# A change to a kernel

A Trainium2 kernel in raw Bass. Each change is traced through the code before it is run; then its result is given, and at the end why.

## The inputs

From the reference program:

~~~python
D_MODEL = 1024
BATCH = 1
SEQ = 512
DEPTH = 2
DEC_BATCH = 1
DEC_SEQ = 64
PAST_LEN = 1024
CHUNK = 64
HEAD_DIM = 64
A_HEADS = 4
A_WIDTH = A_HEADS * HEAD_DIM
A_BAND_CHUNKS = 8
A_WINDOW = A_BAND_CHUNKS * CHUNK
REL_MAX = 128
REL_SIZE = REL_MAX + CHUNK
B_HEADS = 8
B_WIDTH = B_HEADS * HEAD_DIM
Q_BLOCK = 128
C_GROUPS = 4
C_GROUP_W = 64
C_WIDTH = C_GROUPS * C_GROUP_W
C_CHUNK = 128
N_BRANCH = 3
P_TOTAL = 3 * A_WIDTH + 3 * B_WIDTH + B_HEADS + 2 * C_WIDTH + N_BRANCH * D_MODEL
D_FF = 2752
FFN_RES = 0.5
N_MOD = 9
RMS_EPS = 1e-6
NEG_INF = -1e30
FORGET_BIAS_INIT = 3.0
kernel_name = "hybrid_streaming_encoder_step"
_drawn_inputs = setup_inputs
def setup_inputs(seed: int = 0) -> dict:
    key = jax.random.key(seed)
    ks = jax.random.split(key, 26)
    def nrm(k, shape, s=1.0):
        return jax.random.normal(k, shape, jnp.float32) * s
    a_rows = min(A_WINDOW, PAST_LEN)
    return {
        "x_prompt": nrm(ks[0], (BATCH, SEQ, D_MODEL)),
        "x_sample": nrm(ks[1], (DEC_BATCH, DEC_SEQ, D_MODEL)),
        "c_prompt": nrm(ks[2], (BATCH, D_MODEL)),
        "c_sample": nrm(ks[3], (DEC_BATCH, D_MODEL)),
        "cache_a_k": nrm(ks[4], (DEPTH, DEC_BATCH, a_rows, A_HEADS, HEAD_DIM)),
        "cache_a_v": nrm(ks[5], (DEPTH, DEC_BATCH, a_rows, A_HEADS, HEAD_DIM)),
        "cache_b_k": nrm(ks[6], (DEPTH, DEC_BATCH, PAST_LEN, B_HEADS, HEAD_DIM)),
        "cache_b_v": nrm(ks[7], (DEPTH, DEC_BATCH, PAST_LEN, B_HEADS, HEAD_DIM)),
        "cache_b_logf": jax.nn.log_sigmoid(FORGET_BIAS_INIT + nrm(ks[8], (DEPTH, DEC_BATCH, PAST_LEN, B_HEADS))),
        "w_ada": nrm(ks[9], (DEPTH, D_MODEL, N_MOD * D_MODEL), 0.5 * D_MODEL ** -0.5),
        "b_ada": nrm(ks[10], (DEPTH, N_MOD * D_MODEL), 0.02),
        "norm_g": 1.0 + nrm(ks[11], (DEPTH, 6, D_MODEL), 0.01),
        "ffn_w1": nrm(ks[12], (DEPTH, 2, D_MODEL, 2 * D_FF), D_MODEL ** -0.5),
        "ffn_w2": nrm(ks[13], (DEPTH, 2, D_FF, D_MODEL), D_FF ** -0.5),
        "w_in": nrm(ks[14], (DEPTH, D_MODEL, P_TOTAL), D_MODEL ** -0.5),
        "b_forget": FORGET_BIAS_INIT + nrm(ks[15], (DEPTH, B_HEADS), 0.1),
        "b_gate": nrm(ks[16], (DEPTH, N_BRANCH * D_MODEL), 0.02),
        "a_rel_bias": nrm(ks[17], (DEPTH, A_HEADS, REL_SIZE), 0.5),
        "c_vnorm_g": 1.0 + nrm(ks[18], (DEPTH, C_WIDTH), 0.01),
        "c_spatial_w": nrm(ks[19], (DEPTH, C_GROUPS, C_CHUNK, C_CHUNK), C_CHUNK ** -0.5),
        "c_spatial_b": 1.0 + nrm(ks[20], (DEPTH, C_GROUPS, C_CHUNK), 0.1),
        "w_br_a": nrm(ks[21], (DEPTH, A_WIDTH, D_MODEL), A_WIDTH ** -0.5),
        "w_br_b": nrm(ks[22], (DEPTH, B_WIDTH, D_MODEL), B_WIDTH ** -0.5),
        "w_br_c": nrm(ks[23], (DEPTH, C_WIDTH, D_MODEL), C_WIDTH ** -0.5),
        "w_out": nrm(ks[24], (DEPTH, D_MODEL, D_MODEL), D_MODEL ** -0.5),
    }
def setup_inputs(seed=0):
    import zlib
    import numpy as np
    out = dict(_drawn_inputs(seed))
    spreads = {}
    factors = {'cache_b_logf': 46.388,
     'norm_g': 5.156,
     'b_gate': 8.0,
     'a_rel_bias': 3.011,
     'c_vnorm_g': 22.884,
     'cache_b_v': 3.444,
     'b_forget': 4.128}
    for name, (base, spread) in spreads.items():
        noise = np.random.default_rng([zlib.crc32(name.encode()), seed]).standard_normal(out[name].shape)
        drawn = base * np.exp(spread * noise) if base else spread * noise
        out[name] = jnp.asarray(drawn.astype(out[name].dtype))
    for name, factor in factors.items():
        out[name] = (out[name] * factor).astype(out[name].dtype)
    return out
~~~

## The kernel

This version passes the check below. Parts that the changes do not touch are left out, as marked.

~~~python
import numpy as np
import concourse.bass as bass
from concourse import mybir
F32 = mybir.dt.float32
F32R = mybir.dt.float32r
ACT = mybir.ActivationFunctionType
ALU = mybir.AluOpType
AXX = mybir.AxisListType.X
P = 128
D_MODEL = 1024
SEQ = 512
DEC = 64
TOK = SEQ + DEC
HALF = TOK // 2
DEPTH = 2
PAST = 1024
A_WIN = 512
HD = 64
A_HEADS, B_HEADS = 4, 8
CHUNK = 64
REL_MAX = 128
C_GROUPS = 4
D_FF = 2752
KD = D_MODEL // P
KF = -(-D_FF // P)
N_MOD = 9
N_ADA = N_MOD * KD
NT = 5
EPS = 1e-6
NEG = -1e30
FAR = 3e38
A_PAIRS, B_PAIRS = A_HEADS // 2, B_HEADS // 2
# ... lines 33 to 39 stand in the diff
EST, VAR, R1 = range(3)
SHIFT, TOTAL_P, INVERSE = range(3)
NCONST, NMASK = 2, 3
IDENT, ONES = range(NCONST)
TRI_GT, CAUSAL, TRI_LE = range(NMASK)
SH = 2
# ... lines 46 to 53 left out
TAIL = D_FF - (KF - 1) * P
# ... lines 55 to 64 left out
def running(counts):
    at, base = [0] * (len(counts[0]) - 1), {}
    for name, *n in counts:
        base[name] = tuple(at)
        at = [x + y for x, y in zip(at, n)]
    return base, tuple(at)
# ... lines 71 to 81 left out
def f2_count(l, ab, o):
    inside = [u for u in range(KD) if f2_tiles(u)[-1] % CHUNK_TILES != CHUNK_TILES - 1]
    return (2 * l + (ab == "b")) * len(inside) + sum(u <= o for u in inside)
# ... lines 85 to 94 left out
PIECES = (F2_PIECES, OUT_PIECES, F2_PIECES)
PIECE_AT = (0, len(F2_PIECES), len(F2_PIECES) + len(OUT_PIECES))
N_PIECES = sum(len(x) for x in PIECES)
# ... lines 98 to 101 left out
H_GROUPS = ((0, 1), (1, 2), (2, 4), (4, 6), (6, 8))
OUT_H = ((0, 4), (4, 6), (6, 8))
def pieces(j, b=None):
    want = BOTH if b is None else (b,)
    return [p for p, (_, halves) in enumerate(PIECES[j]) if halves == want]
# ... lines 107 to 112 left out
def columns(b):
    return slice(b * HALF, (b + 1) * HALF)
def moving(b):
    return columns(0) if b == 0 else slice(HALF, TOK + SH)
def spans(halves):
    all_spans = [(0, 0, slice(0, HALF)), (1, 0, slice(HALF, SEQ)), (1, 1, slice(SEQ, TOK))]
    return [s for s in all_spans if s[0] in halves]
# ... lines 120 to 123 left out
class Signal:
    def __init__(self, nc, name, per_layer, slots=0, step=1):
        self.sem = nc.alloc_semaphore(name)
        self.per_layer, self.slots, self.step = per_layer, slots, step
    def done(self, l, n):
        return (l * self.per_layer + n + 1) * self.step + self.slots
    def free(self, l, n):
# ... lines 131 to 136 stand in the diff
WORK = HEAD_WORK + (1, 1, 1, 1) * (TWINS - 1)
HEAD_UNITS = (0, 0, 0, 0, 1, 1, 1, 2)
def stage_work(st):
    n = STAGE_ENDS[st] - (STAGE_ENDS[st - 1] if st else LEAD)
    out = list(WORK)
    for at in (11, 19, 23, 15, 5, 3, 2, 22, 18, 14, 10, 7, 6):
        if sum(out) > n:
            out[at] -= 1
    assert sum(out) == n and min(out) >= 0, (st, n, out)
    return out
def taken_at(st, part):
    done, end = STAGE_ENDS[st - 1] if st else LEAD, st * TRI + (part + 1) * KD
    for step, n in enumerate(stage_work(st)):
        done += n
        if done >= end:
            at = step - len(HEAD_WORK)
            unit = HEAD_UNITS[step] if at < 0 else 2 + 2 * (at // 4) + (0, 1, 1, 2)[at % 4]
            return min(UNITS - 1, unit + (part == 1))
def unit_shape(u, cached):
    hh, i = UNIT[u]
    if i < 4:
        return hh, i, P, P * (i + 1), i + 1, [(0, P * (i + 1))]
# ... lines 159 to 172 stand in the diff
        n = int(np.prod(shape[1:])) * 4
        if at is None and n >= ALIGN * SLOTS:
            arena[0] = (arena[0] + ALIGN - 1) // ALIGN * ALIGN
        if at is None:
            at = arena[0]
            arena[0] += (n + 31) // 32 * 32
# ... lines 179 to 197 left out
    mask = sb("mask", [P, NMASK, P], at=ada_at)
# ... lines 199 to 201 left out
    const = sb("const", [P, NCONST, P])
# ... lines 203 to 211 left out
    row = sb("row", [P, 3, PROBS])
# ... lines 213 to 233 left out
    SC = PAST + DEC
    at = [att]
    def sa(name, shape, keep=True):
        t = sb(name, shape, at=at[0])
        if keep:
            at[0] += int(np.prod(shape[1:])) * 4
        return t
# ... lines 241 to 248 stand in the diff
    w_mix = sb("w_mix", [P, C_GROUPS, P], at=sp_at + NT * 1024)
    c_gain = sb("c_gain", [P, 256], at=sp_at + NT * 1024 + 2048)
    cache_k = sa("cache_k", [P, PAST])
    cache_v = sa("cache_v", [P, 8, P])
    q_st = sa("q_stage", [P, TOK])
    k_st = sa("k_stage", [P, TOK])
    v_st = sa("v_stage", [P, TOK])
    nxt = sa("next", [P, 3, TOK])
    v_tok = sa("v_tok", [P, NT, P])
    cache_f = sa("cache_f", [P, 8, B_HEADS])
    later_f = sa("later_f", [P, 8, B_HEADS])
    earlier_f = sa("earlier_f", [P, 4, B_HEADS])
    c_mix = sa("c_mix", [P, 2, TOK])
    logf = sa("logf", [P, NT, B_HEADS])
    b_forget = sa("b_forget", [P, B_HEADS])
    own_decay = sa("own_decay", [P, 2, P])
    b_gate = sa("b_gate", [P, 3, KD])
    assert at[0] <= nc.sbuf_usable_end
    ps = nc.alloc_psum_tensor("ps", [P, 8, 512], F32)
    pair = [ps[:, 2 * p:2 * p + 2, 0:HALF] for p in range(4)]
    sum_y = [ps[:, bank, 0:HALF] for bank in (4, 7)]
    def shifted(p):
        return ps[:, 2 * p + 1, HALF:HALF + SH]
    ada_ps = ps[:, 6, 0:ADA_COLS]
    ada_turn = ps[:, 7, 0:ADA_COLS]
    start_ps = ps[:, 5:7, 0:HALF]
    first_ps = ps[:, 7, 0:ADA_COLS]
    first_turn = [ps[:, 7, ADA_COLS:2 * ADA_COLS], ps[:, 1, 0:ADA_COLS]]
# ... lines 277 to 284 stand in the diff
    S = lambda *a, **k: Signal(nc, *a, **k)
    raw_full = [S(f"raw_full{s}", 0, step=16) for s in range(SLOTS)]
    hi_ready = S("hi_ready", 0)
    lo_ready = S("lo_ready", 0)
    chunk_done = S("chunk_done", 0)
    acc_free = [S(f"acc_free{s}", GROUP_N[s], 1) for s in (0, 1)]
    first_full = [S(f"first_full{s}", 0, step=16) for s in range(4)]
    first_used = S("first_used", 0)
    ada_full = [S(f"ada_full{s}", 0, step=16) for s in (0, 1)]
# ... lines 294 to 331 left out
    tail_in = S("tail_in", 2, step=32)
# ... lines 333 to 335 left out
    cond_in = S("cond_in", 0, step=16)
    h_in = S("h_in", 0, step=16)
    start_in = S("start_in", 0, step=16)
    small_in = S("small_in", 0, step=16)
    roll_out = S("roll_out", 2, step=16)
    mix_in = S("mix_in", 7, step=16)
# ... lines 342 to 352 left out
    vc_ready = S("vc_ready", 1)
    mixed = S("mixed", 1)
    mix_ready = S("mix_ready", 1)
    strip_in = S("strip_in", A_PAIRS, step=16)
    ck_in = S("ck_in", NP - 1, step=16)
# ... lines 358 to 364 stand in the diff
    k_staged = S("k_staged", NP)
    v_staged = S("v_staged", NP)
    v_turned = S("v_turned", NP)
    v_ready = S("v_ready", NP)
    scores_ready = S("scores_ready", NSEG)
    scores_taken = S("scores_taken", NSEG, 2)
    exp_ready = S("exp_ready", NP * UNITS)
    norm_ready = S("norm_ready", NP * UNITS)
    prob_turned = S("prob_turned", NP * UNITS, PROBS)
    prob_t_ready = S("prob_t_ready", NP * UNITS, 1)
    o_summed = S("o_summed", NP * TWINS, 1)
    o_high = S("o_high", NP * TWINS + 2)
    o_taken = S("o_taken", NP * TWINS + 2, 1)
    oc_made = S("oc_made", 2)
    branch_done = S("branch_done", 2 * KD)
    out_kv = S("out_kv", 2 * NP, step=16)
    kv_free = S("kv_free", NP, 1)
    out_small = S("out_small", 2, step=16)
    out_h = S("out_h", 0, step=16)
    def x_index(n, b, k):
        return (n * 2 + b) * KD + k
    def h_index(j, b, k):
        return (j * 2 + b) * len(H_GROUPS) + next(i for i, (k0, k1) in enumerate(H_GROUPS) if k0 <= k < k1)
    def shifts(l, n):
        at = (l * N_MOD + 3 * n) * KD
# ... lines 390 to 398 left out
    def _(sp):
        sp.dma_start(cond[:, :, :], ins["cond"]).then_inc(cond_in.sem, 16)
        sp.dma_start(h[:, :, :], ins["x"]).then_inc(h_in.sem, 16)
        for name, dst in (("const", const[:, :, :]), ("b_ada", ada_all[:, :, :])):
# ... lines 403 to 412 left out
        def mixer_inputs(l):
# ... lines 414 to 418 left out
            sp.dma_start(mask[:, :, :], ins["mask"]).then_inc(mix_in.sem, 16)
            sp.dma_start(b_gate[:, :, :].rearrange("p a b -> p (a b)"), row_of("b_gate", l)).then_inc(mix_in.sem, 16)
            sp.dma_start(cache_k[:, :], row_of("ck_b", l * B_PAIRS)).then_inc(first_ck_in.sem, 16)
            sp.dma_start(cache_v[:, :, :].rearrange("p t n -> p (t n)"), row_of("cv_b", l * B_PAIRS)
                         ).then_inc(first_cv_in.sem, 16)
        def load(l, ph, i, src, index):
# ... lines 425 to 427 left out
            sp.dma_start(w_in[:, c % SLOTS, :], src[index:index + 1, :, :].rearrange("a p n -> p (a n)")
# ... lines 429 to 434 left out
        for l in range(DEPTH):
# ... lines 436 to 439 left out
            for name, out in (("cache_a_k", "roll_k"), ("cache_a_v", "roll_v")):
                sp.dma_start(outs[out][l:l + 1, :, :], ins[name][l:l + 1, DEC:A_WIN, :]).then_inc(roll_out.sem, 16)
# ... lines 442 to 461 left out
        for b in BOTH:
            for k0, k1 in OUT_H:
                sp.wait_ge(h_ready.sem, h_ready.done(DEPTH - 1, h_index(2, b, k1 - 1)))
                sp.dma_start(outs["h"][:, k0:k1, columns(b)], h[:, k0:k1, columns(b)]).then_inc(out_h.sem, 16)
    @block.tensor
    def _(pe):
        credits(pe, [prob_turned, o_summed])
        mm, turn_in = nc.tensor.matmul, nc.tensor.transpose
        def split_tile(out, c, t, hi, lo, cols, first, last, halves=BOTH):
# ... lines 471 to 487 left out
        def pair_free(l, ph, p, i):
            pe.wait_ge(acc_free[p].sem, acc_free[p].free(l, GROUP_AT[ph][p] + i))
        def whole_chunk(l, ph, i, p, group, hi, lo, cols, gate=None):
# ... lines 491 to 500 left out
        def sum_of_y(l, j, b):
            pe.wait_ge(y_added.sem, y_added.done(l, last_piece(j, b)))
            mm(sum_y[b], const[:, ONES, :], acc_y[:, columns(b)], start=True, stop=True).then_inc(sum_y_ready.sem, 1)
        def bands_of_h(l, j, b, k0):
            pe.wait_ge(sq_h_ready.sem, sq_h_ready.done(l, x_index(j, b, k0 + BANDS - 1)))
# ... lines 506 to 515 left out
        def first_group(l, ph, n):
            j = (l, n - 1) if n else (l - 1, 2)
            first = (l, n) == (0, 0)
# ... lines 519 to 546 left out
        def start_squares():
            for k0 in (0, BANDS):
                pe.wait_ge(start_sq.sem, start_sq.done(0, k0 + BANDS - 1))
# ... lines 550 to 663 left out
        def project_ahead(l, j):
            if j < (NP - 1) * TRI:
                project_tile(l, 2 + j // TRI, j % TRI)
            elif j < (NP - 1) * TRI + 2 * KD:
# ... lines 668 to 695 left out
        def before_pairs(l):
# ... lines 697 to 701 left out
            for t in range(NT):
                m = P if t < 4 else DEC
                r = turn_in(ps[0:m, 4, t * 8:t * 8 + 8], nxt[0:8, 2, t * P:t * P + m], const[0:8, IDENT, 0:8])
# ... lines 705 to 707 left out
            for t in range(NT):
                m = P if t < 4 else DEC
                for c in (0, 1):
                    at = (t % 2) * 256 + c * P
                    r = turn_in(ps[0:m, 5 + t // 2, at:at + P], nxt[:, c, t * P:t * P + m], const[:, IDENT, :])
# ... lines 713 to 715 left out
            mm(ps[0:B_HEADS, 4, 128:128 + DEC], logf[0:DEC, 4, :], mask[0:DEC, TRI_LE, 0:DEC],
               start=True, stop=True)
            pe.wait_ge(vc_copied.sem, vc_copied.done(l, 0))
            for t in range(4):
                o = ps[0:B_HEADS, 7, t * P:(t + 1) * P]
                mm(o, logf[:, t, :], mask[:, TRI_LE, :], start=True, stop=t == 0)
                if t:
                    mm(o, earlier_f[:, t, :], const[:, ONES, :], start=False, stop=True)
            for t in range(8):
                o = ps[0:B_HEADS, 5 + t // 4, (t % 4) * P:(t % 4 + 1) * P]
                r = mm(o, cache_f[:, t, :], mask[:, TRI_GT, :], start=True, stop=t == 7)
                if t < 7:
                    r = mm(o, later_f[:, t, :], const[:, ONES, :], start=False, stop=True)
# ... lines 729 to 732 left out
            for T in (0, 1):
                for hh in (0, 1):
                    g, rows = 2 * T + hh, slice(HD * hh, HD * hh + HD)
                    for n in range(4):
                        mm(ps[rows, 5 + T, n * P:(n + 1) * P], v_tok_c[:, n, g * HD:(g + 1) * HD],
                           w_mix[:, g, :], start=True, stop=True)
                    r = mm(ps[rows, 7, T * DEC:(T + 1) * DEC], v_tok_c[0:DEC, 4, g * HD:(g + 1) * HD],
                           w_mix[0:DEC, g, 0:DEC], start=True, stop=True)
            r.then_inc(mixed.sem, 1)
            project(l, 2, 6, LEAD)
        def stage(l, st, cached, seg0, work):
            base = st * UNITS
# ... lines 745 to 751 stand in the diff
                for hh in (0, 1):
                    rows = slice(hh * HD, hh * HD + HD)
                    if i == 4 and c0 >= cached:
# ... lines 755 to 772 stand in the diff
                n, u = st * TWINS + pair_no, 2 * pair_no
                _, i, m, nk, nb, _ = unit_shape(u, cached)
                pe.wait_ge(prob_t_ready.sem, prob_t_ready.done(l, base + u + 1))
                pe.wait_ge(o_taken.sem, o_taken.free(l, n))
                if i == 4:
                    landed = cv_in.done(l, st - 1) if st else first_cv_in.done(l, 0)
                    pe.wait_ge(cv_in.sem if st else first_cv_in.sem, landed)
                for b in range(nb):
                    w = min(P, nk - b * P)
                    for hh in (0, 1):
                        cols = slice(hh * HD, hh * HD + HD)
                        if i < 4:
# ... lines 785 to 792 stand in the diff
            pe.wait_ge(o_taken.sem, o_taken.free(l, st * TWINS))
            for t in range(NT):
                m = P if t < 4 else DEC
                out = turned[:, t * P:(t + 1) * P] if t < 4 else v_more
                r = turn_in(out, v_st[:, t * P:t * P + m], const[:, IDENT, :])
            r.then_inc(v_turned.sem, 1)
            work()
            pe.wait_ge(q_staged.sem, q_staged.done(l, st))
            pe.wait_ge(k_staged.sem, k_staged.done(l, st))
# ... lines 802 to 811 stand in the diff
                scores(SAMPLE, 2)
            work()
            pe.wait_ge(v_ready.sem, v_ready.done(l, st))
            weigh(0)
            work()
            for pair_no in range(1, TWINS):
                if pair_no + 1 < TWINS:
                    scores(pair_no + 1)
                for u in (2 * pair_no, 2 * pair_no + 1):
# ... lines 821 to 823 left out
                weigh(pair_no)
                work()
        def merge(l):
            for m in range(KD):
# ... lines 828 to 833 left out
                if m == 0:
                    pe.wait_ge(o_taken.sem, o_taken.done(l, NP * TWINS + 1))
# ... lines 836 to 844 left out
        for l in range(DEPTH):
# ... lines 846 to 848 left out
            for b in range(B_PAIRS):
                stage(l, b, PAST, b * SEGS_B, projected(l, b))
            for a in range(A_PAIRS):
                stage(l, B_PAIRS + a, A_WIN, B_PAIRS * SEGS_B + a * SEGS_A, projected(l, B_PAIRS + a))
# ... lines 853 to 856 left out
    def _(act):
        credits(act, [prob_t_ready, acc_free[0]])
        A, copy = nc.scalar.activation, nc.scalar.copy
        begun = [0]
        def split_hi():
# ... lines 862 to 866 left out
            copy(w_hi[:, c % SLOTS, :], w_in[:, c % SLOTS, :]).then_inc(hi_ready.sem, 1)
        def chunk_over(l, ph, i):
            act.wait_ge(chunk_done.sem, chunk_done.done(0, chunk(l, ph, i)))
        def ffn_up(l, ab):
# ... lines 871 to 881 left out
            for i in range(KF - 1):
# ... lines 883 to 889 left out
                for g, part in ((0, slice(0, SEQ)), (1, slice(SEQ, TOK))):
                    r = A(sil[:, i, part], sil[:, i, part], ACT.Silu, bias=c_col[:, 2 * (i % 2), g:g + 1])
                r.then_inc(sil_ready.sem, 1)
                act.wait_ge(hid_ready.sem, hid_ready.done(l, mine + i))
                copy(hid_hi[:, i, :], hid[:, i, :]).then_inc(prod_hi.sem, 1)
# ... lines 895 to 901 left out
            copy(hid_hi[:, KF - 1, :], tail_hid[:, :]).then_inc(prod_hi.sem, 1)
# ... lines 903 to 919 left out
        def evict(l, j, p):
            o, halves = PIECES[j][p]
            n, out = PIECE_AT[j] + p, y_pair(j, o)[0]
            act.wait_ge(y_added.sem, y_added.free(l, n))
            if halves == BOTH:
                A(two(sq[:, n % 2, 0:TOK]), pair[out], ACT.Square).then_inc(sq_ready.sem, 1)
            else:
                A(sq[:, n % 2, columns(halves[0])], pair[out][:, halves[0], :], ACT.Square).then_inc(sq_ready.sem, 1)
# ... lines 928 to 946 left out
        def high_shift(l, n):
            copy(x_hi[:, :, TOK:TOK + SH], shifts(l, n)).then_inc(shift_high.sem, 1)
# ... lines 949 to 956 left out
        def boundary(l, j, done):
            for b in BOTH:
# ... lines 959 to 968 left out
                for k in range(KD):
                    act.wait_ge(h_ready.sem, h_ready.done(l, h_index(j, b, k)))
                    make_x(nl, n, b, k)
                    if b == 0:
                        if k == 1:
                            split_hi()
                        late = pieces(j, 1)
# ... lines 976 to 985 left out
        def ffn_down(l, ab, j):
# ... lines 987 to 992 left out
            def full(o):
# ... lines 994 to 1003 left out
            full_tiles(l, j, full)
            boundary(l, j, half)
        def out_down(l):
            def full(i):
# ... lines 1008 to 1016 left out
            full_tiles(l, 1, full)
# ... lines 1018 to 1028 left out
        def before_pairs(l):
            for s in range(3):
                chunk_over(l, "tri", s)
                copy(c_col[:, s, :], shifted(s))
                r = copy(two(nxt[:, s, :]), pair[s])
# ... lines 1034 to 1045 left out
            for t in range(NT):
                m = P if t < 4 else DEC
                src = ps[0:m, 5 + t // 2, (t % 2) * 256:(t % 2) * 256 + 256]
                A(v_tok_c[0:m, t, :], src, ACT.Square, accum_out=c_stat[0:m, 0, t:t + 1])
            act.drain()
            for t in range(NT):
                m = P if t < 4 else DEC
                src = ps[0:m, 5 + t // 2, (t % 2) * 256:(t % 2) * 256 + 256]
                copy(v_tok_c[0:m, t, :], src)
# ... lines 1055 to 1060 left out
            nc.scalar.mul(f_rows[:, 0:SEQ], ps[0:B_HEADS, 7, :], -1.0)
            copy(f_rows[:, SEQ:SEQ + PAST].rearrange("p (b n) -> p b n", b=2), ps[0:B_HEADS, 5:7, :])
            nc.scalar.mul(f_rows[:, SEQ + PAST:SEQ + SC], ps[0:B_HEADS, 4, 128:128 + DEC], -1.0
# ... lines 1064 to 1069 left out
        def take_v(l, T):
            act.wait_ge(v_scaled.sem, v_scaled.done(l, T - 1))
            act.wait_ge(kv_free.sem, kv_free.free(l, T - 1))
            for g, part in ((0, slice(0, SEQ)), (1, slice(SEQ, TOK))):
                r = A(v_st[:, part], nxt[:, 2, part], ACT.Identity, bias=c_col[:, 5, g:g + 1])
            r.then_inc(v_staged.sem, 1)
        def stage_q(l, st):
            act.wait_ge(q_scaled.sem, q_scaled.done(l, st))
            for g, part in ((0, slice(0, SEQ)), (1, slice(SEQ, TOK))):
                r = A(q_st[:, part], nxt[:, 0, part], ACT.Identity, bias=c_col[:, 3, g:g + 1], scale=HD ** -0.5)
            r.then_inc(q_staged.sem, 1)
        def stage(l, st, cached, seg0, o_tile, last):
            base = st * UNITS
            split_hi()
            act.wait_ge(v_turned.sem, v_turned.done(l, st))
            copy(v_tok[:, 0:4, :].rearrange("p t n -> p (t n)"), turned)
# ... lines 1086 to 1106 stand in the diff
                n = st * TWINS + pair_no
                act.wait_ge(o_summed.sem, o_summed.done(l, n))
                copy(o_hi[:, o_tile, i * P:i * P + m], att_out[:, 0:m]).then_inc(o_high.sem, 1)
            expo(0)
            expo(1)
            for u in range(UNITS):
                if u and u % 2 == 0:
# ... lines 1114 to 1121 stand in the diff
                if u in (3, 6):
                    split_hi()
                if last and u == UNITS - 3:
                    stage_q(l, st + 1)
            take_o(TWINS - 1)
        def merge(l):
            act.preload_act_table(ACT.Sigmoid)
            for m in range(KD):
                g0, g1 = GROUP_AT["gate"]
                for br, (s, group) in enumerate(((0, g0 + 3 * m), (1, g1 + 3 * m), (0, g0 + 3 * m + 1))):
# ... lines 1132 to 1134 left out
                    for g, part in ((0, slice(0, SEQ)), (1, slice(SEQ, TOK))):
                        r = A(sig[:, br, part], sig[:, br, part], ACT.Sigmoid, bias=c_col[:, br, g:g + 1])
# ... lines 1137 to 1139 left out
                copy(m_hi[:, m, :], msum[:, :]).then_inc(prod_hi.sem, 1)
# ... lines 1141 to 1157 left out
        for l in range(DEPTH):
# ... lines 1159 to 1161 left out
            for b in range(B_PAIRS):
                stage(l, b, PAST, b * SEGS_B, b + A_PAIRS, True)
            seg0 = B_PAIRS * SEGS_B
            stage(l, B_PAIRS, A_WIN, seg0, 0, True)
            stage(l, B_PAIRS + 1, A_WIN, seg0 + SEGS_A, 1, False)
            for c in (0, 1):
                act.wait_ge(oc_made.sem, oc_made.done(l, c))
                copy(o_hi[:, NP + c, :], nxt[:, c, :]).then_inc(o_high.sem, 1)
# ... lines 1170 to 1175 left out
    def _(dve):
        credits(dve, [acc_free[1], y_added, scores_taken, o_taken])
        V = nc.vector
# ... lines 1179 to 1187 left out
        def ffn_up(l, ab):
# ... lines 1189 to 1193 left out
            for i in range(KF - 1):
# ... lines 1195 to 1199 left out
                elif i == 1:
# ... lines 1201 to 1241 left out
        def add_y(l, j, p):
            o, halves = PIECES[j][p]
# ... lines 1244 to 1251 left out
            else:
                dve.wait_ge(y_added.sem, y_added.done(l, n - 1))
                V.tensor_tensor(total, total, more, ALU.add).then_inc(y_added.sem, 1)
# ... lines 1255 to 1274 left out
        def norm_of_y(l, j, b):
            cols = columns(b)
# ... lines 1277 to 1282 left out
        def new_h(l, j, b, i):
            k0, k1 = H_GROUPS[i]
# ... lines 1285 to 1367 left out
        def ada_copy(src):
            V.tensor_copy(ada_sum[:, :], src).then_inc(ada_copied.sem, 1)
# ... lines 1370 to 1400 left out
        def forget(l):
# ... lines 1402 to 1436 left out
            for t in range(2, 4):
                dve.drain()
                V.tensor_tensor(earlier_f[:, t, :], earlier_f[:, t - 1, :], logf[:, t - 1, :], ALU.add)
            for t in range(5, -1, -1):
                dve.drain()
                r = V.tensor_tensor(later_f[:, t, :], later_f[:, t + 1, :], cache_f[:, t + 1, :], ALU.add)
            r.then_inc(f_sums_in.sem, 1)
        def before_pairs(l):
            norm_of_h(l, 0)
            for group in ((2,), (0, 1)):
# ... lines 1447 to 1451 left out
                for s in group:
                    for g, part in ((0, slice(0, SEQ)), (1, slice(SEQ, TOK))):
                        V.tensor_scalar(nxt[:, s, part], nxt[:, s, part], c_col[:, s, g:g + 1], None, ALU.add)
# ... lines 1455 to 1461 left out
            below = mask[:, TRI_LE:TRI_LE + 1, :].to_broadcast((P, C_GROUPS, P))
# ... lines 1463 to 1466 left out
            for t in range(NT):
                m = P if t < 4 else DEC
# ... lines 1469 to 1476 left out
            for T in (0, 1):
                V.tensor_tensor(c_mix[:, T, 0:SEQ].rearrange("p (t n) -> p t n", t=4),
                                ps[:, 5 + T, :].rearrange("p (t n) -> p t n", t=4),
                                c_bias[:, T:T + 1, :].to_broadcast((P, 4, P)), ALU.add)
                r = V.tensor_tensor(c_mix[:, T, SEQ:TOK], ps[:, 7, T * DEC:(T + 1) * DEC], c_bias[:, T, 0:DEC],
                                    ALU.add)
# ... lines 1483 to 1486 left out
        def take_q(l, T):
# ... lines 1488 to 1491 left out
            V.tensor_scalar(c_col[:, 3, :], shifted(0), HD ** -0.5, None, ALU.mult).then_inc(acc_free[0].sem, 1)
# ... lines 1493 to 1510 left out
        def stage_k(l, st):
            if st:
                dve.wait_ge(scores_ready.sem, scores_ready.done(l, last_segment(st - 1)))
            dve.wait_ge(kv_free.sem, kv_free.free(l, st))
            for g, part in ((0, slice(0, SEQ)), (1, slice(SEQ, TOK))):
                r = V.tensor_scalar(k_st[:, part], nxt[:, 1, part], c_col[:, 4, g:g + 1], None, ALU.add)
            r.then_inc(k_staged.sem, 1)
# ... lines 1518 to 1562 stand in the diff
                dve.wait_ge(o_high.sem, o_high.done(l, n))
                V.tensor_tensor(o_lo[:, o_tile, cols], att_out[:, 0:m], o_hi[:, o_tile, cols], ALU.subtract
                                ).then_inc(o_taken.sem, 1)
            if last:
                take_q(l, st + 2)
            else:
                take_u(l, 0)
            split_lo()
            logits(0)
            logits(1)
# ... lines 1573 to 1585 stand in the diff
                    split_lo()
                if not last and u == taken_at(st, 1):
                    take_u(l, 1)
                if last and u == taken_at(st, 1):
                    take_k(l, st + 2)
                if last and u == taken_at(st, 2):
                    take_v(l, st + 2)
                if last and u == max(UNITS - 3, taken_at(st, 1)):
                    stage_k(l, st + 1)
            take_o(TWINS - 1)
        def merge(l):
            for m in range(KD):
                g0, g1 = GROUP_AT["gate"]
                for br, s in enumerate((0, 1, 0)):
# ... lines 1600 to 1603 left out
                    V.tensor_scalar(c_col[:, br, :], shifted(s), b_gate[:, br, m:m + 1], None, ALU.add
# ... lines 1605 to 1615 left out
                V.tensor_tensor(msum[:, :], msum[:, :], mtmp[:, :], ALU.add)
# ... lines 1617 to 1621 left out
                V.tensor_tensor(msum[:, :], msum[:, :], mtmp[:, :], ALU.add).then_inc(merged.sem, 1)
# ... lines 1623 to 1649 left out
        for l in range(DEPTH):
# ... lines 1651 to 1653 left out
            for b in range(B_PAIRS):
                stage(l, b, PAST, b * SEGS_B, b + A_PAIRS, True)
            seg0 = B_PAIRS * SEGS_B
            stage(l, B_PAIRS, A_WIN, seg0, 0, True)
            stage(l, B_PAIRS + 1, A_WIN, seg0 + SEGS_A, 1, False)
            dve.drain()
            for c in (0, 1):
                for g, part in ((0, slice(0, SEQ)), (1, slice(SEQ, TOK))):
                    V.scalar_tensor_tensor(out=nxt[:, c, part], in0=nxt[:, c, part], scalar=c_col[:, 6 + c, g:g + 1],
                                           in1=c_mix[:, c, part], op0=ALU.add, op1=ALU.mult)
            dve.drain()
            dve.sem_inc(oc_made.sem, 2)
            for c in (0, 1):
                dve.wait_ge(o_high.sem, o_high.done(l, NP * TWINS + c))
                V.tensor_tensor(o_lo[:, NP + c, :], nxt[:, c, :], o_hi[:, NP + c, :], ALU.subtract
                                ).then_inc(o_taken.sem, 1)
# ... lines 1670 to 1675 left out
    def _(pool):
        pool.sem_inc(kv_free.sem, kv_free.slots)
        def dma(dst, src, signal):
            nc.gpsimd.dma_start(dst, src).then_inc(signal.sem, 16)
        def row_of(name, index):
            return ins[name][index:index + 1, :, :].rearrange("a p n -> (a p) n")
        def ada_load(l, ab, s):
            for n in ada_slot(l, ab, s):
# ... lines 1684 to 1687 left out
                dma(ada_w[:, n % 2, :], row_of("ada", n), ada_full[n % 2])
# ... lines 1689 to 1691 left out
        def caches(l, ab, index):
            n = PAST if ab == "b" else A_WIN
            dma(cache_k[:, 0:n], row_of("ck_" + ab, index), ck_in)
            dma(cache_v[:, 0:n // P, :].rearrange("p t n -> p (t n)"), row_of("cv_" + ab, index), cv_in)
        def strip_rows(l, a):
            dma(strip[:, :, :].rearrange("p a n -> p (a n)"), row_of("strip", l * A_PAIRS + a), strip_in)
# ... lines 1698 to 1703 stand in the diff
                logf[:, :, :].rearrange("p t h -> p (t h)"), out_small)
            pool.wait_ge(f_rows_ready.sem, f_rows_ready.done(l, 0))
            dma(scratch[l:l + 1, :, :].rearrange("a h n -> (a h) n"), f_rows[:, :], rows_out)
            pool.wait_ge(vc_ready.sem, vc_ready.done(l, 0))
            dma(outs["vc"][l:l + 1, :, :].rearrange("a p n -> (a p) n"), v_tok_c[0:DEC, 4, :], out_small)
            pool.wait_ge(rows_out.sem, rows_out.done(l, 0))
# ... lines 1710 to 1716 stand in the diff
                dma(outs["kv"][l:l + 1, :, t:t + 1, :].rearrange("a p t n -> (a p) (t n)"), src[:, :],
                    out_kv)
            pool.wait_ge(out_kv.sem, out_kv.done(l, 2 * st + 1))
            pool.sem_inc(kv_free.sem, 1)
            if after is None:
# ... lines 1722 to 1731 stand in the diff
            if after == "b":
                decay_rows(l, st + 1, decay_p, 0, SEQ, decay_p_in)
            else:
                strip_rows(l, st + 1 - B_PAIRS)
        for l in range(DEPTH):
            ada_loads(l, "a")
            mixer_outputs(l)
            for b in range(B_PAIRS - 1):
                stage(l, b, b + 4, b + 8, "b")
            stage(l, B_PAIRS - 1, B_PAIRS + 3, B_PAIRS + 7, "a")
            stage(l, B_PAIRS, 0, 2, "a")
            stage(l, B_PAIRS + 1, 1, 3, None)
# ... lines 1744 to 1749 left out
def constants():
    j, k = np.arange(P)[:, None], np.arange(P)[None, :]
    out = np.zeros((P, NCONST, P), np.float32)
    out[:, IDENT] = j == k
    out[:, ONES] = 1.0
    mask = np.zeros((P, NMASK, P), np.float32)
    mask[:, TRI_GT] = j > k
    mask[:, TRI_LE] = j <= k
    mask[:, CAUSAL] = np.where(k > j, np.float32(NEG), np.float32(0))
    return out, mask
def tiles(w, k_tiles, chunks):
    n, rows, cols = w.shape
    kt = k_tiles // chunks
    w = w.reshape(n, chunks, kt, P, cols // P, P)
    return np.ascontiguousarray(w.transpose(0, 4, 1, 3, 2, 5)).reshape(n * (cols // P) * chunks, P, kt * P)
def layout(v):
# ... lines 1766 to 1771 left out
    g["const"], g["mask"] = constants()
# ... lines 1773 to 1777 left out
    full = w1[..., 0:D_FF - TAIL].reshape(DEPTH * 2, D_MODEL, 2, KF - 1, P).transpose(0, 1, 3, 2, 4)
    w1 = np.concatenate([full.reshape(DEPTH * 2, D_MODEL, -1),
# ... lines 1780 to 1786 left out
    fb0 = 3 * A_HEADS * HD + 3 * B_HEADS * HD
# ... lines 1788 to 1793 left out
    for first, heads in ((3 * A_HEADS * HD, B_HEADS), (0, A_HEADS)):
        for pr in range(heads // 2):
            triples += [column_tile(first + part * heads * HD + pr * P) for part in range(3)]
# ... lines 1797 to 1806 left out
    g["c_bias"] = np.broadcast_to(cb, (DEPTH, 2, 2, HD, P)).transpose(0, 2, 3, 1, 4).reshape(DEPTH, P, 2 * P)
    g["cache_f"] = f["cache_b_logf"][:, 0].reshape(DEPTH, 8, P, B_HEADS).transpose(0, 2, 1, 3).reshape(DEPTH, P, 64)
    g["c_spatial"] = f["c_spatial_w"].transpose(0, 3, 1, 2).reshape(DEPTH, P, C_GROUPS * P)
    for name in ("cache_a_k", "cache_a_v"):
        g[name] = f[name].reshape(DEPTH, A_WIN, A_HEADS * HD)
    p, c = np.arange(P)[:, None], np.arange(STRIP)[None, :]
    rel = np.clip(p - (c - 512), -(CHUNK - 1), REL_MAX) + CHUNK - 1
    strip = f["a_rel_bias"][:, :, rel].transpose(0, 2, 1, 3)
    strip = np.where(((p < CHUNK) & (c >= 512 + CHUNK))[None, :, None, :], np.float32(NEG), strip)
# ... lines 1816 to 1841 left out
    def sample(t, heads, before=None):
# ... lines 1843 to 1852 left out
~~~

## The check

Each version is built for the chip and then run in the instruction-level simulator with its race detector on. The run must end, and the outputs must be finite and agree with the reference within bounds. A version can fail by a data race, a semaphore race, a deadlock, NaN or inf, wrong values, a read of memory that it has not written, or a refusal by the build. The simulator fills memory that was never written with NaN and refuses most reads of bytes that still belong to an earlier tile.

## Change 1, to the kernel above

~~~diff
--- before.py
+++ after.py
@@ -33,7 +33,7 @@
 NP = A_PAIRS + B_PAIRS
 UNITS = 10
 TWINS = UNITS // 2
-SEGS_A, SEGS_B = 12, 14
+SEGS_A, SEGS_B = 10, 11
 NSEG = B_PAIRS * SEGS_B + A_PAIRS * SEGS_A
 PROBS = 3
 STRIP = 640
@@ -131,6 +131,8 @@
         return l * self.per_layer + n + 1
 UNIT = [(hh, i) for i in (0, 4, 3, 2, 1) for hh in (0, 1)]
 SAMPLE = 1
+SU = 2 * SAMPLE
+S_PART = 4
 LEAD = 11
 STAGE_ENDS = (35, 59, 83, 107, 130, (NP - 1) * TRI + 4 * KD)
 HEAD_WORK = (1, 1, 2, 2, 1, 2, 1, 1)
@@ -159,14 +161,18 @@
     nk = cached + DEC
     return hh, i, DEC, nk, cached // P + 1, [(c, min(c + 512, nk)) for c in range(0, nk, 512)]
 def segment(u, e, cached):
-    u0 = u // 2 * 2
-    return sum(len(unit_shape(v, cached)[5]) for v in range(u0)) + 2 * e + u - u0
+    n = len(unit_shape(SU, cached)[5])
+    return u if u < SU else SU + e if u == SU else u - 2 + n
 def last_of_unit(u, cached):
     return segment(u, len(unit_shape(u, cached)[5]) - 1, cached)
+def sample_blocks(part, cached):
+    blocks = [(b, P) for b in range(cached // P)] + [(cached // P, DEC)]
+    return blocks[:S_PART] if part == 0 else blocks[S_PART:]
 def last_segment(st):
     return min(st + 1, B_PAIRS) * SEGS_B + max(0, st + 1 - B_PAIRS) * SEGS_A - 1
 def last_user(u):
-    return u - PROBS if u >= PROBS else max(v for v in range(UNITS) if v % PROBS == u) - UNITS
+    v = u - PROBS if u >= PROBS else max(v for v in range(UNITS) if v % PROBS == u) - UNITS
+    return SU + 1 if v == SU else v
 def build_program(nc, ins, outs):
     arena = [(nc.sbuf_base + 31) // 32 * 32]
     def sb(name, shape, dt=F32, at=None):
@@ -241,8 +247,10 @@
     f_rows = sa("f_rows", [B_HEADS, SEQ + SC], keep=False)
     prob = sa("prob", [P, PROBS, SC])
     prob_t = sa("prob_t", [P, 2, TOK])
+    samples_t = prob_t[:, :, :].rearrange("p a n -> p (a n)")
     sp_at = at[0]
-    decay_s = sa("decay_s", [P, 2, SC])
+    decay_s = sa("decay_s", [P, SC])
+    at[0] += SC * 4
     decay_p = sa("decay_p", [P, 2, SEQ])
     strip = sb("strip", [P, 2, STRIP], at=sp_at)
     v_tok_c = sb("v_tok_c", [P, NT, 256], at=sp_at)
@@ -277,8 +285,8 @@
     score = [ps[:, 4, :], ps[:, 5, :]]
     turned = ps[:, 6, :]
     att_out = ps[:, 7, 0:P]
-    turned_more = ps[:, 7, 256:256 + DEC]
-    v_more = ps[0:DEC, 7, 320:320 + P]
+    turned_more = ps[0:DEC, 7, 256:256 + P]
+    v_more = ps[0:DEC, 7, 384:384 + P]
     scratch = nc.dram_tensor("f_scratch", (DEPTH, B_HEADS, SEQ + SC), F32, kind="Internal").ap()
     def two(ap):
         return ap.rearrange("p (b n) -> p b n", b=2)
@@ -358,7 +366,7 @@
     cv_in = S("cv_in", NP - 1, step=16)
     first_ck_in = S("first_ck_in", 1, step=16)
     first_cv_in = S("first_cv_in", 1, step=16)
-    decay_s_in = S("decay_s_in", B_PAIRS, step=16)
+    decay_s_in = S("decay_s_in", B_PAIRS, step=32)
     decay_p_in = S("decay_p_in", B_PAIRS, step=16)
     rows_out = S("rows_out", 1, step=16)
     q_staged = S("q_staged", NP)
@@ -745,7 +753,8 @@
             def scores(pair_no, e=0):
                 _, i, m, _, _, segs = unit_shape(2 * pair_no, cached)
                 c0, c1 = segs[e]
-                pe.wait_ge(scores_taken.sem, scores_taken.free(l, seg0 + segment(2 * pair_no + 1, e, cached)))
+                n = segment(2 * pair_no, e, cached) + (pair_no != SAMPLE)
+                pe.wait_ge(scores_taken.sem, scores_taken.free(l, seg0 + n))
                 if i == 4 and e == 0:
                     landed = ck_in.done(l, st - 1) if st else first_ck_in.done(l, 0)
                     pe.wait_ge(ck_in.sem if st else first_ck_in.sem, landed)
@@ -755,18 +764,28 @@
                         k = k_st[rows, SEQ:TOK]
                     else:
                         k = cache_k[rows, c0:c1] if i == 4 else k_st[rows, c0:c1]
-                    mm(score[hh][0:m, 0:c1 - c0], q_st[rows, i * P:i * P + m], k, start=True, stop=True
-                       ).then_inc(scores_ready.sem, 1)
+                    out = score[hh][0:m, 0:c1 - c0] if i < 4 else score[e % 2][rows, 0:c1 - c0]
+                    r = mm(out, q_st[rows, i * P:i * P + m], k, start=True, stop=True)
+                    if i < 4 or hh:
+                        r.then_inc(scores_ready.sem, 1)
             def turn(u):
                 hh, i, m, nk, nb, _ = unit_shape(u, cached)
                 n = base + u
                 pe.wait_ge(norm_ready.sem, norm_ready.done(l, n))
                 pe.wait_ge(prob_t_ready.sem, prob_t_ready.free(l, n))
-                if nb > 8:
-                    pe.wait_ge(o_taken.sem, o_taken.free(l, st * TWINS + u // 2))
+                if u // 2 == SAMPLE:
+                    blocks = sample_blocks(u - SU, cached)
+                    if blocks[-1][0] >= 2 * S_PART:
+                        pe.wait_ge(o_taken.sem, o_taken.free(l, st * TWINS + SAMPLE))
+                    for b, w in blocks:
+                        at = b % S_PART * P
+                        out = turned[0:w, at:at + P] if b < 2 * S_PART else turned_more
+                        r = turn_in(out, prob[:, SU % PROBS, b * P:b * P + w], const[:, IDENT, :])
+                    r.then_inc(prob_turned.sem, 1)
+                    return
                 for b in range(nb):
                     w = min(P, nk - b * P)
-                    out = turned[0:w, b * m:(b + 1) * m] if b < 8 else turned_more[0:w, :]
+                    out = turned[0:w, b * m:(b + 1) * m]
                     r = turn_in(out, prob[0:m, u % PROBS, b * P:b * P + w], const[0:m, IDENT, 0:m])
                 r.then_inc(prob_turned.sem, 1)
             def weigh(pair_no):
@@ -785,8 +804,11 @@
                             v = v_tok[:, b, cols]
                         else:
                             v = cache_v[:, b, cols] if b < nb - 1 else v_tok[0:w, 4, cols]
-                        r = mm(att_out[cols, 0:m], v, prob_t[0:w, hh, b * m:(b + 1) * m],
-                               start=b == 0, stop=b == nb - 1)
+                        if i < 4:
+                            pt = prob_t[0:w, hh, b * m:(b + 1) * m]
+                        else:
+                            pt = samples_t[0:w, b * P + hh * HD:b * P + hh * HD + m]
+                        r = mm(att_out[cols, 0:m], v, pt, start=b == 0, stop=b == nb - 1)
                 r.then_inc(o_summed.sem, 1)
             work()
             pe.wait_ge(v_staged.sem, v_staged.done(l, st))
@@ -802,10 +824,10 @@
             scores(0)
             work()
             scores(SAMPLE)
+            scores(SAMPLE, 1)
             work()
             turn(0)
             work()
-            scores(SAMPLE, 1)
             turn(1)
             work()
             if cached == PAST:
@@ -1086,21 +1108,26 @@
             copy(v_tok[0:DEC, 4, :], v_more).then_inc(v_ready.sem, 1)
             def expo(u):
                 hh, i, m, nk, nb, _ = unit_shape(u, cached)
-                p = u % PROBS
+                p, m = u % PROBS, P if u == SU else m
                 act.wait_ge(scores_taken.sem, scores_taken.done(l, seg0 + last_of_unit(u, cached)))
                 A(prob[0:m, p, 0:nk], prob[0:m, p, 0:nk], ACT.Exp, scale=-1.0, bias=row[0:m, SHIFT, p:p + 1],
-                  accum_out=row[0:m, TOTAL_P, p:p + 1]).then_inc(exp_ready.sem, 1)
+                  accum_out=row[0:m, TOTAL_P, p:p + 1]).then_inc(exp_ready.sem, 2 if u == SU else 1)
             def take_turned(u):
                 hh, i, m, nk, nb, _ = unit_shape(u, cached)
                 n = base + u
                 act.wait_ge(prob_turned.sem, prob_turned.done(l, n))
                 act.wait_ge(o_summed.sem, o_summed.free(l, st * TWINS + u // 2))
-                part = nk % P
-                full = nb - 1 if part else nb
-                r = copy(prob_t[:, hh, 0:full * m], turned[:, 0:full * m])
-                if part:
-                    src = turned[0:part, full * m:nb * m] if full < 8 else turned_more[0:part, :]
-                    r = copy(prob_t[0:part, hh, full * m:nb * m], src)
+                if i < 4:
+                    r = copy(prob_t[:, hh, 0:nk], turned[:, 0:nk])
+                else:
+                    blocks = sample_blocks(u - SU, cached)
+                    full = [b * P for b, w in blocks if w == P]
+                    if full:
+                        r = copy(samples_t[:, full[0]:full[-1] + P], turned[:, 0:len(full) * P])
+                    b, w = blocks[-1]
+                    if w < P:
+                        src = turned_more if b >= 2 * S_PART else turned[0:w, 0:P]
+                        r = copy(samples_t[0:w, b * P:b * P + P], src)
                 r.then_inc(prob_t_ready.sem, 1)
             def take_o(pair_no):
                 _, i, m, _, _, _ = unit_shape(2 * pair_no, cached)
@@ -1114,8 +1141,8 @@
                     take_o(u // 2 - 1)
                 take_turned(u)
                 if u == 1:
-                    expo(2)
-                if 0 < u < UNITS - 2:
+                    expo(SU)
+                if 1 < u < UNITS - 2:
                     expo(u + 2)
                 if last and u == taken_at(st, 2):
                     take_v(l, st + 2)
@@ -1518,45 +1545,64 @@
         def stage(l, st, cached, seg0, o_tile, last):
             base = st * UNITS
             is_b = cached == PAST
-            def logits(u, part=slice(None)):
+            def logits(u):
                 hh, i, m, nk, nb, segs = unit_shape(u, cached)
-                p, first = u % PROBS, part.start in (None, 0)
-                if first:
-                    dve.wait_ge(prob_turned.sem, prob_turned.done(l, base + last_user(u)))
-                if first and is_b and hh == 0 and i in (0, 4):
-                    sem = decay_s_in if i else decay_p_in
-                    dve.wait_ge(sem.sem, sem.done(l, st))
+                p = u % PROBS
+                dve.wait_ge(prob_turned.sem, prob_turned.done(l, base + last_user(u)))
                 if not is_b and u == 0:
                     dve.wait_ge(strip_in.sem, strip_in.done(l, st - B_PAIRS))
-                if first and is_b and hh == 0:
-                    late = decay_p[:, :, i * P:i * P + P] if i < 4 else decay_s[0:m, :, PAST:SC]
-                    causal = mask[0:m, CAUSAL:CAUSAL + 1, 0:m].to_broadcast((m, 2, m))
-                    V.tensor_tensor(own_decay[0:m, :, 0:m], late, causal, ALU.add)
+                if u == SU:
+                    sample_logits(p, nk - m, segs)
+                    return
+                if is_b and u == 0:
+                    dve.wait_ge(decay_p_in.sem, decay_p_in.done(l, st))
+                if is_b and hh == 0:
+                    causal = mask[:, CAUSAL:CAUSAL + 1, :].to_broadcast((P, 2, P))
+                    V.tensor_tensor(own_decay[:, :, :], decay_p[:, :, i * P:i * P + P], causal, ALU.add)
                     dve.drain()
-                shift = row[0:m, SHIFT, p:p + 1]
-                for e, (c0, c1) in list(enumerate(segs))[part]:
-                    bank = score[hh]
-                    dve.wait_ge(scores_ready.sem, scores_ready.done(l, seg0 + segment(u, e, cached)))
-                    for k0, k1 in ((c0, nk - m), (nk - m, nk)) if is_b and c0 < nk - m < c1 else ((c0, c1),):
+                shift = row[:, SHIFT, p:p + 1]
+                dve.wait_ge(scores_ready.sem, scores_ready.done(l, seg0 + segment(u, 0, cached)))
+                for k0, k1 in ((0, nk - m), (nk - m, nk)) if is_b and nk > m else ((0, nk),):
+                    if not is_b:
+                        d = strip[:, hh, 512 - P * i:512 - P * i + nk]
+                    elif k0 == nk - m:
+                        d = own_decay[:, hh, :]
+                    else:
+                        d = decay_p[:, hh, 0:k1]
+                    if k0:
+                        dve.drain()
+                    r = V.tensor_tensor_reduce(prob[:, p, k0:k1], score[hh][:, k0:k1], d, -1.0,
+                                               shift if k0 else FAR, ALU.add, ALU.min, shift)
+                r.then_inc(scores_taken.sem, 1)
+            def sample_logits(p, own, segs):
+                halves = [(hh, slice(hh * HD, hh * HD + HD)) for hh in (0, 1)]
+                if is_b:
+                    dve.wait_ge(decay_s_in.sem, decay_s_in.done(l, st))
+                    for hh, rows in halves:
+                        V.tensor_tensor(own_decay[rows, 0, 0:DEC], decay_s[rows, PAST:SC], mask[rows, CAUSAL, rows],
+                                        ALU.add)
+                    dve.drain()
+                for e, (k0, k1) in enumerate(segs):
+                    dve.wait_ge(scores_ready.sem, scores_ready.done(l, seg0 + segment(SU, e, cached)))
+                    if k0:
+                        dve.drain()
+                    for hh, rows in ((0, slice(0, P)),) if is_b else halves:
                         if not is_b:
-                            k = k0 + (512 - P * i if i < 4 else 0)
-                            d = strip[0:m, hh, k:k + k1 - k0]
-                        elif k0 == nk - m:
-                            d = own_decay[0:m, hh, 0:m]
+                            d = strip[rows, hh, k0 + hh * DEC:k1 + hh * DEC]
                         else:
-                            d = (decay_p if i < 4 else decay_s)[0:m, hh, k0:k1]
-                        if k0:
-                            dve.drain()
-                        r = V.tensor_tensor_reduce(prob[0:m, p, k0:k1], bank[0:m, k0 - c0:k1 - c0], d, -1.0,
+                            d = own_decay[rows, 0, 0:DEC] if k0 == own else decay_s[rows, k0:k1]
+                        shift = row[rows, SHIFT, p:p + 1]
+                        r = V.tensor_tensor_reduce(prob[rows, p, k0:k1], score[e % 2][rows, 0:k1 - k0], d, -1.0,
                                                    shift if k0 else FAR, ALU.add, ALU.min, shift)
                     r.then_inc(scores_taken.sem, 1)
             def normalize(u):
                 m, nk, p = *unit_shape(u, cached)[2:4], u % PROBS
+                m = P if u == SU else m
                 dve.wait_ge(exp_ready.sem, exp_ready.done(l, base + u))
                 V.reciprocal(row[0:m, INVERSE, p:p + 1], row[0:m, TOTAL_P, p:p + 1])
                 dve.drain()
                 V.tensor_scalar(prob[0:m, p, 0:nk], prob[0:m, p, 0:nk], row[0:m, INVERSE, p:p + 1], None, ALU.mult
-                                ).then_inc(norm_ready.sem, 1)
+                                ).then_inc(norm_ready.sem, 2 if u == SU else 1)
             def take_o(pair_no):
                 _, i, m, _, _, _ = unit_shape(2 * pair_no, cached)
                 n, cols = st * TWINS + pair_no, slice(i * P, i * P + m)
@@ -1573,13 +1619,12 @@
             for u in range(UNITS):
                 if u % 2 == 0:
                     normalize(u)
-                    normalize(u + 1)
+                    if u != SU:
+                        normalize(u + 1)
                 if u and u % 2 == 0:
                     take_o(u // 2 - 1)
                 if u == 1:
-                    for e in range(len(unit_shape(2 * SAMPLE, cached)[5])):
-                        logits(2, slice(e, e + 1))
-                        logits(3, slice(e, e + 1))
+                    logits(SU)
                 elif 1 < u < UNITS - 2:
                     logits(u + 2)
                 if u in (4, 7):
@@ -1698,6 +1743,10 @@
         def decay_rows(l, b, dst, c0, c1, signal):
             src = scratch[l:l + 1, b * 2:b * 2 + 2, c0:c1].rearrange("a h n -> (a h) n")
             dma(dst[:, :, :], src.partition_broadcast(P), signal)
+        def sample_decay_rows(l, b):
+            for hh in (0, 1):
+                src = scratch[l:l + 1, b * 2 + hh:b * 2 + hh + 1, SEQ:SEQ + SC].rearrange("a h n -> (a h) n")
+                dma(decay_s[hh * HD:hh * HD + HD, :], src.rearrange("h n -> (h n)").partition_broadcast(HD), decay_s_in)
         def mixer_outputs(l):
             pool.wait_ge(f_sums_in.sem, f_sums_in.done(l, 0))
             dma(outs["logf"][l:l + 1, :, :].rearrange("a p n -> (a p) n"),
@@ -1710,7 +1759,7 @@
             decay_rows(l, 0, decay_p, 0, SEQ, decay_p_in)
             pool.wait_ge(mixed.sem, mixed.done(l, 0))
             pool.wait_ge(out_small.sem, out_small.done(l, 1))
-            decay_rows(l, 0, decay_s, SEQ, SEQ + SC, decay_s_in)
+            sample_decay_rows(l, 0)
         def stage(l, st, k_tile, v_tile, after):
             for staged, src, t in ((k_staged, k_st, k_tile), (v_staged, v_st, v_tile)):
                 pool.wait_ge(staged.sem, staged.done(l, st))
@@ -1722,10 +1771,10 @@
                 return
             pool.wait_ge(o_summed.sem, o_summed.done(l, st * TWINS + SAMPLE))
             if after == "b":
-                seen = st * SEGS_B + last_of_unit(2 * SAMPLE + 1, PAST)
+                seen = st * SEGS_B + last_of_unit(SU, PAST)
                 pool.wait_ge(scores_taken.sem, scores_taken.done(l, seen))
                 caches(l, "b", l * B_PAIRS + st + 1)
-                decay_rows(l, st + 1, decay_s, SEQ, SEQ + SC, decay_s_in)
+                sample_decay_rows(l, st + 1)
             else:
                 caches(l, "a", l * A_PAIRS + st + 1 - B_PAIRS)
             pool.wait_ge(scores_taken.sem, scores_taken.done(l, last_segment(st)))
~~~

### Trace

1. Inventory in diff order.
 - `SEGS_A, SEGS_B` become 10 and 11. `SU` = 2 and `S_PART` = 4 are added.
 - `segment`, `last_user` and `sample_blocks` renumber the score segments, the slot users and the sample blocks.
 - `samples_t` is a flat view of `prob_t`. `decay_s` loses its head axis, with `at[0] += SC * 4` after it.
 - `turned_more` and `v_more` move inside bank 7. `decay_s_in` takes step 32.
 - PE: `scores`, `turn`, `weigh`, and `scores(SAMPLE, 1)` earlier.
 - ACT: `expo`, `take_turned`. DVE: `logits`, `sample_logits`, `normalize`.
 - Pool: `sample_decay_rows` and `seen`.

2. Numbering. For B, nk = 1088, so the sample has segments (0,512), (512,1024), (1024,1088). Units 0 and 1 give 0 and 1, the sample gives 2 to 4, unit 4 gives 5 and unit 9 gives 10: 11 in all. For A the sample has 2, and unit 9 gives 9: 10 in all. PE increments `scores_ready` once per unit for `i < 4` and once per sample segment (`if i < 4 or hh`). DVE increments `scores_taken` likewise. `logits(3)` is called nowhere, since `elif 1 < u` starts at `logits(4)`. The counts match.

3. Score banks: can PE overwrite a bank still being read? `free` returns n + 1 with two credits, so it demands segments up to n - 2.
 - Pair 0: n = 1, so the previous stage is wholly taken.
 - Sample e = 0, 1, 2: n = 2, 3, 4 demand segments 0, 1, 2, which last used banks 4, 5, 4. These are the banks that `score[e % 2]` picks.
 - Pair 2 in B: n = 6 demands segment 4, so both banks are free.
 Every reuse is covered.

4. Two matmuls of one sample segment write partitions 0-63 and 64-127 of one bank, with row tiles 0 and 64. The PSUM page of the Trainium skill quotes that different row tiles may not access a bank at once, yet its measured collision is per bank and quadrant. It reports different quadrants of one bank as clean for two engines. Here the column tiles differ too, so the quadrants are disjoint, and each `start=True` clears only the quadrants it writes. The measured rule lets this through. The broader quoted sentence leaves a residual risk.

5. Slot users. The sample holds slot 2 and is read by turns 2 and 3. Unit 5 (slot 2) gets v = 2, which `last_user` turns into 3, so it waits for the second turn. Unit 6 gets 3, unit 8 gets 5. Unit 2 gets 8 - 10 = -2, the previous stage's last slot-2 user. In the first stage done(-3) is 1, met by the three credits. Closed.

6. Does the new wait of `logits(5)` on turn 3 close a cycle? Turn 3 needs `norm_ready` (by `normalize(2)`, DVE u = 2), ACT's `take_turned(2)`, and for B `o_taken` from `take_o(0)`, also DVE u = 2. `logits(5)` stands at DVE u = 3, after both. `take_turned(2)` needs `weigh(0)`, which PE issues before. `scores(2)` needs segment 4, taken at DVE u = 1. No cycle there. `scores(SAMPLE, 1)` earlier needs `logits(1)`, which directly follows the `logits(0)` already awaited by e = 0. Segment 4 of B still follows turn 1, and `normalize(1)` precedes `logits(SU)`. No wait points backwards.

7. Double increments. `exp_ready`: 1 + 1 + 2 + 6 = 10 = UNITS, since `expo` runs 0, 1, SU, 4..9. `norm_ready` likewise. Turns 2 and 3 wait for base + 3 and base + 4; the sample's normalize moves the value from base + 2 to base + 4. `then_inc(..., 2)` sits on an engine instruction. The Trainium skill gives compute increments as 1, while the code already adds 2 through `sem_inc`. No printed line refuses it on an instruction; this is a small build risk.

8. DVE sample arithmetic, B. `own_decay[rows, 0, 0:DEC]` takes `mask[rows, CAUSAL, rows]`, whose lower half is columns 64:128 and repeats the causal triangle. All operands start at the same partition. A drain separates the write from the read at k0 = 1024 = `own`. `decay_s` holds head 0 on rows 0-63 and head 1 on 64-127, as the matmuls place the heads. The shift chain is drained before each k0 > 0.

9. A strip: is `k0 + hh * DEC` right? `rel` depends on p - c, so row p + 64 at column c + 64 equals row p at column c. The top column is 576 + 64 = 640 = `STRIP`. The printed NEG mask touches p < 64 at c >= 576 only, beyond the unshifted columns. Lines 1816 on are left out; a chunk band would shift in the same way. It holds on what is printed.

10. Turning. B part 0: blocks 0-3 fill `turned[:, 0:512]`. Part 1: blocks 4-7 fill it again, and block 8 is [128,64] turned to [64,128] in `turned_more`, bank 7 columns 256:384. `v_more` is 384:512, so the bank ends exactly and neither meets `att_out`. A part 1 is block 4 alone in `turned[0:64, 0:128]`. `prob_t_ready.free` keeps part 1 behind ACT's copy of part 0.

11. `samples_t` is 2 x 576 = 1152 columns, and block 8 ends at 9 x 128 = 1152. `weigh` reads `b * P + hh * HD` for 64 columns, only 64 rows in the last block, which are the rows written. `take_turned(2)` waits for `weigh(0)` and `take_turned(4)` for `weigh(1)`. Bank 7: turn 3 waits for `take_o(0)`, and `weigh(1)` waits for both copies. Reads and writes are ordered.

12. Uninitialised rows? `expo(SU)` and `normalize(SU)` use m = 128; all 128 rows of `prob`, SHIFT and TOTAL_P in slot 2 are written first. Nothing unwritten is read.

13. `decay_s`: 4352 bytes plus a 4352-byte hole keep `decay_p` at its address, and total space is unchanged. Two DMAs of 16 give 32 per stage, and the wait takes the full 32. The next pair is issued after `scores_taken` of segment 4, so after the last read of `decay_s`. Stage 0 still follows `mixed` and `out_small`, which guard the overlaid `v_tok_c`.

14. Weighing. No count, slot, bank or shape breaks in the printed lines. The riskiest new access is the pair of sample matmuls in one bank, closed by disjoint quadrants and the wait on `scores_taken`. After it come the increment by 2 and the left-out lines of the strip. The forecast is a pass.

Verdict before the run: it passes the check (chance of passing: 82 in 100).

### Result

The version passed the check. It also gave the right result on a Trainium2 chip.

## Why change 1 passed

A near version failed with a data race:

~~~text
RaceCondition: Single-core race (core 0)
WRITE(decay_p_98) without proper synchronization with prior op READ(v_tok_c_100) that updates out_small to 32, but this WRITE only waited on out_small >= 16. Both are SDMA packets (numbered per (queue, engine) ring, over the whole run, in the order their producers registered them): prior is packets on SWDGE queue 0 (qPoolDynamic) engines 0,1,2,3,4,5,6,7,8,9,10,11,12,13,14,15 (#50 on engine 0); current is packets on SWDGE queue 0 (qPoolDynamic) engines 0,1,2,3,4,5,6,7,8,9,10,11,12,13,14,15 (#51 on engine 0): the two DMAs spray these bytes over their engines differently (or the simulator does no [cut]
[cut]
~~~

From that version to this one:

~~~diff
--- before.py
+++ after.py
@@ -251,4 +251,5 @@
     sp_at = at[0]
     decay_s = sa("decay_s", [P, SC])
+    at[0] += SC * 4
     decay_p = sa("decay_p", [P, 2, SEQ])
     strip = sb("strip", [P, 2, STRIP], at=sp_at)
~~~

The weak place is the overlay at `sp_at`, not the packed sample arithmetic. `v_tok_c` is placed there: 5 × 256 × 4 = 5120 bytes. `w_mix` follows to 7168 and `c_gain` to 8192. `mixer_outputs` calls `decay_rows(l, 0, decay_p, 0, SEQ, decay_p_in)` before `pool.wait_ge(mixed.sem, mixed.done(l, 0))` and before `pool.wait_ge(out_small.sem, out_small.done(l, 1))`. So `decay_p` must lie clear of `v_tok_c` and `w_mix`, which the matmuls before `mixed` read; the lines that read `c_gain` are not printed.

The old `decay_s` took 8704 bytes and gave that clearance. The new one takes 4352. `at[0] += SC * 4` restores `decay_p` to offset 8704.

The near version lacks that line, so `decay_p` covers 4352 to 8448. The DMA of `v_tok_c[0:DEC, 4, :]` to `outs["vc"]` reads 4096 to 5120, so columns 64 to 255 of that slice are shared. That is the message's pair: the read brings `out_small` to 32, the write waited on 16 only.

The deciding rule is the DMA page's: nothing orders DMAs across the 16 engines, so two DMAs that spray the shared bytes over their engines differently are not ordered by their queue, and here the write had no wait on the read's full completion count. Both DMAs go through the same queue, but the message's first reason is that they spray these bytes over their engines differently. `w_mix` and `c_gain` would be overlaid too; the message does not report them.

The trace in hindsight. The forecast was right. Step 13 decided the real risk: the "4352-byte hole" keeps `decay_p` at its address. It did not say why the address matters: the first `decay_p` load precedes the waits on `mixed` and `out_small.done(l, 1)`, which step 13 credits only to the `decay_s` load. The last step instead called the sample matmuls the riskiest access.

Step 5 slips on one index: for unit 2 in the first stage the wait is done(-2), which is 2, while done(-3) is the wait of unit 1. The three credits meet both, so its conclusion stands. Step 9 rested on what is printed; lines 1816 on are left out. The result settles that the doubled `then_inc` builds (step 7), and both runs came out right with the two row tiles in one bank (step 4).

To carry over. When a buffer in an overlaid arena shrinks, recompute the byte offset of every buffer placed after it, and check each against the overlays and against which waits precede its first write.
